# A change to a kernel

A Trainium2 kernel in raw Bass. Each change is traced through the code before it is run; then its result is given, and at the end why.

## The inputs

From the reference program:

~~~python
D_MODEL = 1024
BATCH = 1
SEQ = 512
DEPTH = 2
MIX_WIDTH = D_MODEL
CONV_WIDTH = MIX_WIDTH // 2
CONV_GROUPS = 8
CONV_K = 3
RET_HEADS = 4
RET_WIDTH = MIX_WIDTH - CONV_WIDTH
RET_HEAD_DIM = RET_WIDTH // RET_HEADS
CHUNK = 128
D_FF = 4 * D_MODEL
ROPE_BASE = 10000.0
EPS = 1e-6
N_MOD = 6
IN_SIZES = (CONV_WIDTH, CONV_WIDTH, CONV_WIDTH, RET_WIDTH, RET_WIDTH, RET_WIDTH, RET_WIDTH)
IN_COLS = sum(IN_SIZES)
IN_SPLITS = [int(s) for s in np.cumsum(IN_SIZES)[:-1]]
kernel_name = "hybrid_shortconv_retention_adaln_trunk"
_drawn_inputs = setup_inputs
def setup_inputs(seed: int = 0) -> dict:
    key = jax.random.key(seed)
    ks = jax.random.split(key, 14)
    f32 = jnp.float32
    x = jax.random.normal(ks[0], (BATCH, SEQ, D_MODEL), f32)
    c = jax.random.normal(ks[1], (BATCH, D_MODEL), f32)
    norm1_g = 1.0 + 0.05 * jax.random.normal(ks[2], (DEPTH, D_MODEL), f32)
    w_in = jax.random.normal(ks[3], (DEPTH, D_MODEL, IN_COLS), f32) * D_MODEL ** -0.5
    conv_w = jax.random.normal(ks[4], (DEPTH, CONV_K, CONV_WIDTH), f32) * CONV_K ** -0.5
    ret_norm_g = 1.0 + 0.05 * jax.random.normal(ks[5], (DEPTH, RET_WIDTH), f32)
    w_out = jax.random.normal(ks[6], (DEPTH, MIX_WIDTH, D_MODEL), f32) * MIX_WIDTH ** -0.5
    norm2_g = 1.0 + 0.05 * jax.random.normal(ks[7], (DEPTH, D_MODEL), f32)
    w_up = jax.random.normal(ks[8], (DEPTH, D_MODEL, D_FF), f32) * D_MODEL ** -0.5
    w_down = jax.random.normal(ks[9], (DEPTH, D_FF, D_MODEL), f32) * D_FF ** -0.5
    w_ada = jax.random.normal(ks[10], (DEPTH, D_MODEL, N_MOD * D_MODEL), f32) * (0.5 * D_MODEL ** -0.5)
    b_ada = 0.02 * jax.random.normal(ks[11], (DEPTH, N_MOD * D_MODEL), f32)
    final_g = 1.0 + 0.05 * jax.random.normal(ks[12], (D_MODEL,), f32)
    return {"x": x, "c": c, "norm1_g": norm1_g, "w_in": w_in, "conv_w": conv_w,
            "ret_norm_g": ret_norm_g, "w_out": w_out, "norm2_g": norm2_g,
            "w_up": w_up, "w_down": w_down, "w_ada": w_ada, "b_ada": b_ada,
            "final_g": final_g}
def setup_inputs(seed=0):
    import zlib
    import numpy as np
    out = dict(_drawn_inputs(seed))
    spreads = {}
    factors = {'ret_norm_g': 5.365}
    for name, (base, spread) in spreads.items():
        noise = np.random.default_rng([zlib.crc32(name.encode()), seed]).standard_normal(out[name].shape)
        drawn = base * np.exp(spread * noise) if base else spread * noise
        out[name] = __import__('jax').numpy.asarray(drawn.astype(out[name].dtype))
    for name, factor in factors.items():
        out[name] = (out[name] * factor).astype(out[name].dtype)
    return out
~~~

## The kernel

This version passes the check below. Parts that the changes do not touch are left out, as marked.

~~~python
from contextlib import ExitStack
import concourse.bass as bass
from concourse import mybir
P = 128
D = 1024
T = 512
DEPTH = 2
KT = D // P
HEADS = 4
EPS = 1e-6
SLOTS = 4
UNITS = 100
STEPS = UNITS // SLOTS
MODS = 6 * KT
TOKEN_TILES = T // P
HALVES = (slice(0, T // 2), slice(T // 2, T))
WHOLE = slice(0, T)
HALVES_D = (slice(0, D // 2), slice(D // 2, D))
SQ_MIX, SQ_MLP = 4 + 2 * 4, 6 + 2 * 2
SQ = SQ_MIX + SQ_MLP
FIRST_MODS = 2 * KT
HALF_TILES = 16
U_V, U_QK, U_HEAD, U_OUT = 0, 4, 12, 28
U_UP = (36, 68)
U_DOWN = (52, 84)
EA_QK, EA_HEAD, EA_UP = 0, 8, (16, 32)
EA = 48
ED_HEAD, ED_OUT, ED_DOWN = 0, 8, (20, 28)
ED = 38
XS_H, XS_Y, XS_H2, XS_U = 0, 16, 24, (40, 56)
XS = 72
C_G1, C_G2, C_CONV, C_RET = 0, 8, 16, 28
PARAMS = 32
# ... lines 34 to 36 left out
ALU = mybir.AluOpType
ACT = mybir.ActivationFunctionType
AX_X = mybir.AxisListType.X
def trunk(nc, xT, c_cols, weights, ada, params, bias, final_g, identity, tables, outT):
    with ExitStack() as ctx:
        def sb(name, shape, dt=F32):
            return ctx.enter_context(nc.sbuf_tensor(name, shape, dt))
        def sem(name):
            return ctx.enter_context(nc.semaphore(name))
        arena_at = -(-nc.sbuf_base // 32) * 32
        arena = sb("arena", [P, 16, D])
        over = [arena_at]
        def view(name, shape, dt=F32):
            size = 4
            for n in shape[1:]:
                size *= n
            t = nc.alloc_sbuf_tensor_at(name, shape, dt, offset=over[0])
            over[0] += size
            assert over[0] <= arena_at + 16 * D * 4
            return t
# ... lines 57 to 80 left out
        w_raw = sb("w_raw", [P, SLOTS, D])
        w_hi = sb("w_hi", [P, SLOTS, D], F32R)
        w_lo = sb("w_lo", [P, SLOTS, D], F32R)
        ada_raw = sb("ada_raw", [P, SLOTS, D])
# ... lines 85 to 90 left out
        c_act = sb("c_act", [P, D])
        par = sb("par", [P, DEPTH * PARAMS])
        bia = sb("bia", [P, DEPTH * MODS])
        fin_g = sb("fin_g", [P, KT])
# ... lines 95 to 99 left out
        warm = sb("warm", [P, 1])
        gm = sb("gm", [P, 2, KT])
        eps = sb("eps", [P, 1])
        vsum = sb("vsum", [P, HEADS])
        ones = sb("ones", [P, P])
        mean_d = sb("mean_d", [P, 1])
        mean_e = sb("mean_e", [P, P], F32R)
        buf_a = sb("buf_a", [P, 2, T])
        buf_b = sb("buf_b", [P, 2, T])
        ring = [buf_a[:, 0, :], buf_a[:, 1, :], buf_b[:, 0, :], buf_b[:, 1, :]]
        ssum = sb("ssum", [P, T])
# ... lines 111 to 113 left out
        ps = ctx.enter_context(nc.psum_tensor("ps", [P, 8, T], F32))
        S_BANK = (4, 5, 6, 6)
        S_COL = (0, 0, 0, 256)
        S_AT = (0, 512, 896, 1152)
        STAT, RMS, O = 4, 5, 7
        OUT_BANK = ((6, 7, 0, 1), (2, 3, 6, 7))
        QK_BANK = (6, 7, 2, 3)
        DOWN_BANK = ((2, 3), (6, 7))
        rinv = ps[:, RMS, :]
        c_in, par_in, rope_in, decay_in = sem("c_in"), sem("par_in"), sem("rope_in"), sem("decay_in")
        x_in = [sem(f"x_in{i}") for i in range(2)]
        sh_in = [sem(f"sh_in{i}") for i in range(KT)]
        sc_in = [sem(f"sc_in{i}") for i in range(KT)]
        w_in = [sem(f"w_in{i}") for i in range(SLOTS)]
        ada_in = [sem(f"ada_in{i}") for i in range(SLOTS)]
        consts = sem("consts")
        c_exp, c_step, c_ps, c_ready = sem("c_exp"), sem("c_step"), sem("c_ps"), sem("c_ready")
        w_hi_done = sem("w_hi_done")
        w_lo_done = sem("w_lo_done")
# ... lines 133 to 135 left out
        x_squared, x_added = sem("x_squared"), sem("x_added")
# ... lines 137 to 156 left out
        var_ps, mean_ready = sem("var_ps"), sem("mean_ready")
# ... lines 158 to 162 left out
        def below(value, limit, size=1):
            return nc.s_assert_within(value, 0, limit - size,
                                      skip_runtime_bounds_check_because="under If(l < DEPTH - 1) or If(h < HEADS - 1)")
        @block.sync
        def _(sp):
            def load_weight(l, step, j):
                u = l * UNITS + step * SLOTS + (SLOTS + j)
                sp.wait_ge(w_lo_done, u + 1)
                sp.dma_start(w_raw[:, j, :], weights[bass.ds(below(u, DEPTH * UNITS), 1), :, :].rearrange("a p n -> p (a n)")
                             ).then_inc(w_in[j], 16)
            def load_ada(b, slot, since):
                sp.wait_ge(ada_done, b + (SLOTS - since + 1))
                sp.dma_start(ada_raw[:, slot, :],
                             ada[bass.ds(below(b + FIRST_MODS, DEPTH * MODS), 1), :, :].rearrange("a p n -> p (a n)")
                             ).then_inc(ada_in[slot], 16)
            def load_step(l, step, adas, b, since=SLOTS):
                for j in range(SLOTS):
                    load_weight(l, step, j)
                    for a in range(j * adas // SLOTS, (j + 1) * adas // SLOTS):
                        load_ada(b + a, a % since, since)
            sp.dma_start(c_col[:, 0, :], c_cols).then_inc(c_in, 16)
            sp.dma_start(ident[:], identity).then_inc(c_in, 16)
            for i in range(2):
                sp.dma_start(x[:, 4 * i:4 * i + 4, :], xT[4 * i:4 * i + 4, :, :].rearrange("k p t -> p k t")
                             ).then_inc(x_in[i], 16)
            for i in range(KT):
                sp.dma_start(arena[:, 2 * i, :], ada[2 * i, :, :]).then_inc(sh_in[i], 16)
                sp.dma_start(arena[:, 2 * i + 1, :], ada[2 * i + 1, :, :]).then_inc(sc_in[i], 16)
                if i == 0:
                    sp.dma_start(par[:], params).then_inc(par_in, 16)
                    sp.dma_start(bia[:], bias).then_inc(par_in, 16)
                    sp.dma_start(fin_g[:], final_g).then_inc(par_in, 16)
                    for j in range(SLOTS):
                        sp.dma_start(w_raw[:, j, :], weights[j, :, :]).then_inc(w_in[j], 16)
            with sp.Fori(0, DEPTH) as l:
                b0 = l * MODS
                for j in range(SLOTS):
                    load_weight(l, 0, j)
                with sp.If(l < 1):
                    at = slice(HEADS * T, HEADS * T + 2 * T)
                    sp.dma_start(tab[:, at], tables[:, at]).then_inc(rope_in, 16)
                for j in range(SLOTS):
                    load_ada(b0 + j, j, SLOTS)
                with sp.If(l < 1):
                    at = slice(0, HEADS * T)
                    sp.dma_start(tab[:, at], tables[:, at]).then_inc(decay_in, 16)
                load_step(l, 1, 4, b0 + 4)
                load_step(l, 2, 4, b0 + 8)
# ... lines 211 to 230 left out
            for half, at in enumerate(HALVES):
                for k in range(0, KT, 2):
                    sp.wait_ge(out_ready, half * KT + k + 2)
                    sp.dma_start(outT[k:k + 2, :, at].rearrange("k p t -> p k t"), x[:, k:k + 2, at]
                                 ).then_inc(out_done, 16)
            sp.wait_ge(out_done, 16 * KT)
        @block.tensor
        def _(pe):
            def three(bank, j, k, hi, lo, first, last, at=WHOLE):
                out, hi, lo = ps[:, bank, at], hi[:, at], lo[:, at]
                wh, wl = w_hi[:, j, k * P:(k + 1) * P], w_lo[:, j, k * P:(k + 1) * P]
                nc.tensor.matmul(out, wh, hi, start=first, stop=False, skip_group_check=True)
                nc.tensor.matmul(out, wh, lo, start=False, stop=False, skip_group_check=True)
                return nc.tensor.matmul(out, wl, hi, start=False, stop=last, skip_group_check=True)
            def unit(u, j, bank, hi, lo, k0=0, first=True, last=True):
                pe.wait_ge(w_lo_done, u + (SLOTS + 1))
                for k in range(KT):
                    mm = three(bank, j, k, hi[:, k0 + k, :], lo[:, k0 + k, :], first and k == 0, last and k == KT - 1)
                mm.then_inc(pe_unit, 1)
            def unit_half(j, bank, half, hi, lo, k0=0, first=True, last=True):
                for k in range(KT):
                    mm = three(bank, j, k, hi[:, k0 + k, :], lo[:, k0 + k, :], first and k == 0, last and k == KT - 1,
                               HALVES[half])
                if half:
                    mm.then_inc(pe_unit, 1)
                elif last:
                    mm.then_inc(pe_half, 1)
            def mean_squares(n, half, added, tiles=2):
                pe.wait_ge(ssum_added, added + 2)
                for t in range(half * 2, half * 2 + tiles):
                    mm = nc.tensor.matmul(ps[:, STAT, t:t + 1], ssum[:, t * P:(t + 1) * P], mean_d[:],
                                          start=True, stop=True, skip_group_check=True)
                mm.then_inc(stat_ps, 1)
            def spread(n, half, at):
                pe.wait_ge(norm_r, n * 4 + half * 2)
                nc.tensor.matmul(ps[:, RMS, at], ones[:], ssum[:, at], start=True, stop=True).then_inc(rinv_ps, 1)
            def v_tile(k, t, units, start, last):
                a, b = units
                out = ps[:, t, a * P:b * P].rearrange("p (a n) -> p a n", n=P)
                hh, hl = h_hi[:, k, t * P:(t + 1) * P], h_lo[:, k, t * P:(t + 1) * P]
                wh, wl = w_hi[:, a:b, k * P:(k + 1) * P], w_lo[:, a:b, k * P:(k + 1) * P]
                nc.tensor.matmul(out, hh, wh, start=start, stop=False, skip_group_check=True)
                nc.tensor.matmul(out, hh, wl, start=False, stop=False, skip_group_check=True)
                return nc.tensor.matmul(out, hl, wh, start=False, stop=last, skip_group_check=True)
            def v_end(k0, tiles, xs=None):
                for units in ((0, 2), (2, 4)):
                    for k in range(k0, KT):
                        if xs is not None and units[0] == 0:
                            pe.wait_ge(xs_lo, xs + (k + 1))
                        for t in tiles:
                            mm = v_tile(k, t, units, False, k == KT - 1)
                            if k == KT - 1 and t < 3 and units[0]:
                                mm.then_inc(v_ready, 1)
                    mm.then_inc(pe_unit, 2)
# ... lines 285 to 306 left out
            def first_step(u, xs, n, added):
                def product(half, j, k):
                    return three(j, j, k, h_hi[:, k, :], h_lo[:, k, :], half == 0 and k == 0, k == KT - 1, HALVES[half])
                for j in range(2):
                    pe.wait_ge(w_lo_done, u + (j + SLOTS + 1))
                    for k in range(4):
                        if j == 0:
# ... lines 314 to 320 left out
                for j in (2, 3):
                    pe.wait_ge(w_lo_done, u + (j + SLOTS + 1))
                    for k in range(KT):
                        product(0, j, k)
# ... lines 325 to 333 left out
                        if j == 0:
                            pe.wait_ge(xs_lo, xs + (KT + k + 1))
                        mm = product(1, j, k)
                    mm.then_inc(pe_unit, 1)
            pe.sem_inc(pe_unit, SLOTS)
            pe.sem_inc(o_ps, 1)
            pe.wait_ge(consts, 1)
            for i in range(2):
                pe.wait_ge(c_step, 4 + i)
                nc.tensor.matmul(ps[:, i, :], ones[:], ada_raw[:, 0, i * T:(i + 1) * T], start=True, stop=True
                                 ).then_inc(c_ps, 1)
            pe.wait_ge(x_added, KT - 1)
            mean_squares(0, 0, 0, TOKEN_TILES)
            spread(0, 1, WHOLE)
            pe.wait_ge(c_ready, 2)
            pe.wait_ge(mean_ready, 1)
            for k in range(KT):
                pe.wait_ge(xs_lo, 2 * k + 2)
                if k == 0:
                    for units in ((0, 2), (2, 4)):
                        for j in range(*units):
                            pe.wait_ge(w_lo_done, j + SLOTS + 1)
                        for t in range(TOKEN_TILES):
                            v_tile(0, t, units, units[0] == 0, False)
                elif k < KT - 1:
                    for t in range(TOKEN_TILES):
                        v_tile(k, t, (0, SLOTS), False, False)
            v_end(KT - 1, range(TOKEN_TILES))
            with pe.Fori(0, DEPTH) as l:
                u0, ea, ed, xs = l * UNITS, l * EA, l * ED, l * XS
                for j in range(2 * SLOTS):
                    if j in (2, 3):
                        pe.wait_ge(v_centered, l * TOKEN_TILES + j)
                    elif j >= SLOTS:
                        pe.wait_ge(evac_act, ea + (EA_QK + j - SLOTS + 1))
                    unit(u0 + (U_QK + j), j % SLOTS, QK_BANK[j % SLOTS], h_hi, h_lo)
                with pe.Fori(0, HEADS) as h:
# ... lines 371 to 384 left out
                    nc.tensor.matmul(ps[:, S_BANK[3], S_COL[3]:S_COL[3] + P], k_last[:],
                                     qkT[:, bass.ds(h * 2, 1), 3 * P:T].rearrange("p a t -> p (a t)"),
                                     start=False, stop=True, skip_group_check=True).then_inc(s_ps, 1)
                    pe.wait_ge(evac_act, ea + h * 2 + EA_HEAD)
                    unit(uh + 1, 1, 1, h_hi, h_lo)
# ... lines 390 to 400 left out
                    nc.tensor.matmul(ps[:, STAT, :], mean_e[:], osq_hi[:], start=True, stop=False)
                    nc.tensor.matmul(ps[:, STAT, :], mean_e[:], osq_lo[:], start=False, stop=True).then_inc(var_ps, 1)
                    pe.wait_ge(evac_dve, ed + h * 2 + 2)
                    unit(uh + 3, 3, 3, h_hi, h_lo)
# ... lines 405 to 463 left out
        def _(act):
            def split_hi(l, step, j):
                u = l * UNITS + step * SLOTS + (SLOTS + j)
                act.wait_ge(w_in[j], (l * STEPS + step) * 16 + 32)
                act.wait_ge(pe_unit, u + 1)
                nc.scalar.copy(w_hi[:, j, :], w_raw[:, j, :]).then_inc(w_hi_done, 1)
            def pe_has(l, u):
                act.wait_ge(pe_unit, l * UNITS + u + (SLOTS + 1))
            def qk_high(l, h):
                act.wait_ge(rope_done, l * 8 + h * 2 + 4)
                nc.scalar.copy(q_hi[:], qkT[:, bass.ds(h * 2, 1), :].rearrange("p a t -> p (a t)"))
                nc.scalar.copy(k_hi[:], qkT[:, bass.ds(h * 2 + 1, 1), :].rearrange("p a t -> p (a t)")
                               ).then_inc(qk_hi_done, 1)
            def norm_root(n, half, tiles=2):
                act.wait_ge(stat_ps, n * 2 + half)
                t = slice(half * 2, half * 2 + 2) if tiles == 2 else slice(0, tiles)
                nc.scalar.activation(std[:, t], ps[:, STAT, t], ACT.Sqrt, bias=eps[:, 0:1]).then_inc(norm_std, 1)
            def high(n, which, half, k):
                shift = 2 * k if which == 0 else M_SH2 + k
                act.wait_ge(xr_ready, n * 16 + (half * KT + k - 7))
                nc.scalar.activation(h_hi[:, k, HALVES[half]], ring[k % 4][:, HALVES[half]], ACT.Identity,
                                     bias=mod[:, shift:shift + 1]).then_inc(xs_hi, 1)
            def square(added, s, xk, at=WHOLE):
                act.wait_ge(ssum_added, added + s + 1)
                nc.scalar.activation(buf_a[:, s % 2, at], xk, ACT.Square).then_inc(sq_ready, 1)
            def between(l, step, n, which, squares):
                def tiles(*ks):
                    for k in ks:
                        high(n, which, 0, k)
# ... lines 493 to 503 left out
                squares(3)
                tiles(7)
                split_hi(l, step, 3)
                norm_root(n, 1)
                for k in range(KT):
                    high(n, which, 1, k)
            act.sem_inc(std_ready, 1)
            act.wait_ge(c_in, 32)
            nc.scalar.activation(c_col[:, 1, :], c_col[:, 0, :], ACT.Exp, scale=-1.0).then_inc(c_exp, 1)
            for m in range(KT):
                act.wait_ge(x_in[m // 4], 16)
                if m >= 4:
                    act.wait_ge(x_added, max(m - 4, 1))
                nc.scalar.activation(ring[m % 4], x[:, m, :], ACT.Square).then_inc(x_squared, 1)
                if m in (1, 3):
                    half = HALVES_D[m // 2]
                    act.wait_ge(c_ps, m // 2 + 1)
                    nc.scalar.copy(c_act[:, half], ps[:, m // 2, :]).then_inc(c_ready, 1)
            act.wait_ge(consts, 1)
            nc.scalar.activation(mean_e[:], ones[:], ACT.Copy, scale=1.0 / P).then_inc(mean_ready, 1)
            nc.scalar.activation(warm[:], eps[:], ACT.Sqrt)
            def first_split(j):
                act.wait_ge(w_in[j], 16)
                nc.scalar.copy(w_hi[:, j, :], w_raw[:, j, :]).then_inc(w_hi_done, 1)
            def first_shift(k):
                act.wait_ge(sh_product, k + 1)
                nc.scalar.activation(arena[:, 2 * k, :], arena[:, 2 * k, :], ACT.Identity,
                                     accum_out=sh_sum[:, k:k + 1]).then_inc(sh_summed, 1)
                act.wait_ge(sh_summed, k + 1)
                nc.scalar.activation(mod[:, 2 * k:2 * k + 1], sh_sum[:, k:k + 1], ACT.Identity,
                                     bias=bia[:, 2 * k:2 * k + 1]).then_inc(sh_ready, 1)
            def first_high(k):
                act.wait_ge(xr_ready, k + 1)
                act.wait_ge(sh_ready, k + 1)
                nc.scalar.activation(h_hi[:, k, :], ring[k % 4], ACT.Identity, bias=mod[:, 2 * k:2 * k + 1]
                                     ).then_inc(xs_hi, 2)
            first_split(0)
            norm_root(0, 1, TOKEN_TILES)
            first_split(1)
            act.wait_ge(par_in, 48)
            first_shift(0)
            first_split(2)
            first_high(0)
            first_split(3)
            for k in range(1, KT):
                first_shift(k)
                first_high(k)
            with act.Fori(0, DEPTH) as l:
                for j in range(SLOTS):
                    split_hi(l, 0, j)
                for i in range(2):
                    for j in range(SLOTS):
                        bank = QK_BANK[j]
                        pe_has(l, i * 4 + (U_QK + j))
                        act.wait_ge(rope_done, l * 8 + i * 4 + (j + 1))
                        nc.scalar.copy(buf_b[0:64, j % 2, :], ps[64:128, bank, :])
                        nc.scalar.copy(buf_b[64:128, j % 2, :], ps[0:64, bank, :])
                        nc.scalar.copy(buf_a[:, j % 2, :], ps[:, bank, :]).then_inc(evac_act, 1)
                        split_hi(l, i + 1, j)
                        if i == 1 and j == 1:
                            qk_high(l, 0)
                with act.Fori(0, HEADS) as h:
                    n = l * HEADS + h
                    pe_has(l, h * 4 + U_HEAD)
                    nc.scalar.activation(egr[:], ps[:, 0, :], ACT.Exp, scale=-1.0)
                    nc.scalar.copy(gr[:], ps[:, 0, :]).then_inc(evac_act, 1)
                    split_hi(l, h + 3, 0)
                    pe_has(l, h * 4 + (U_HEAD + 1))
                    nc.scalar.copy(cc, ps[:, 1, :]).then_inc(evac_act, 1)
                    split_hi(l, h + 3, 1)
                    act.wait_ge(rope_done, l * 8 + 10)
                    act.wait_ge(o_ps, n + 2)
                    nc.scalar.activation(buf_a[:, 0, :], ps[:, O, :], ACT.Square).then_inc(osq_ready, 1)
                    act.wait_ge(osq_ready, n + 1)
                    nc.scalar.copy(osq_hi[:], buf_a[:, 0, :]).then_inc(osq_hi_done, 1)
                    split_hi(l, h + 3, 2)
                    act.wait_ge(var_ps, n + 1)
                    nc.scalar.activation(buf_a[:, 1, :], ps[:, STAT, :], ACT.Sqrt, bias=eps[:, 0:1]).then_inc(std_ready, 1)
                    with act.If(h < HEADS - 1):
                        qk_high(l, below(h + 1, HEADS))
                    act.wait_ge(evac_dve, l * ED + h * 2 + (ED_HEAD + 4))
                    nc.scalar.copy(y_hi[:, bass.ds(h * 2, 1), :].rearrange("p a t -> p (a t)"), conv).then_inc(xs_hi, 1)
                    act.wait_ge(gate_step, n * 3 + 3)
                    nc.scalar.copy(y_hi[:, bass.ds(h * 2 + 1, 1), :].rearrange("p a t -> p (a t)"), buf_b[:, 1, :]
# ... lines 588 to 594 left out
                def out_square(half, j):
                    act.wait_ge(evac_dve, l * ED + (2 + ED_OUT + (half + 1) * SLOTS + j + 1))
                    square(added, (half + 1) * SLOTS + j, x[:, SLOTS + j, HALVES[half]], HALVES[half])
# ... lines 598 to 622 left out
                def down_square(half, m):
                    act.wait_ge(evac_dve, l * ED + (2 + ED_DOWN[1] + 6 + half * 2 + m + 1))
                    square(added, 6 + half * 2 + m, x[:, 6 + m, HALVES[half]], HALVES[half])
# ... lines 626 to 635 left out
        def _(dve):
            def split_lo(l, step, j):
                dve.wait_ge(w_hi_done, l * UNITS + step * SLOTS + (SLOTS + j + 1))
                nc.vector.tensor_tensor(w_lo[:, j, :], w_raw[:, j, :], w_hi[:, j, :].bitcast(F32), ALU.subtract
                                        ).then_inc(w_lo_done, 1)
            def pe_has(l, u):
                dve.wait_ge(pe_unit, l * UNITS + u + (SLOTS + 1))
            def reduce_ada(use, slot, j, pair):
                dve.wait_ge(ada_in[slot], use * 16 + 16)
                if j == 0:
                    dve.wait_ge(mod_added, pair + KT)
                nc.vector.tensor_tensor_reduce(out=ada_raw[:, slot, :], in0=ada_raw[:, slot, :], in1=c_act[:],
                                               scale=1.0, scalar=0.0, op0=ALU.mult, op1=ALU.add,
                                               accum_out=ada_sum[:, j:j + 1]).then_inc(ada_done, 1)
            def add_bias(pair, col):
                dve.wait_ge(ada_done, pair * 2 + (SLOTS + 2))
                nc.vector.tensor_tensor(mod[:, bass.ds(col, 2)], ada_sum[:],
                                        bia[:, bass.ds(below(pair * 2 + FIRST_MODS, DEPTH * MODS, 2), 2)],
                                        ALU.add).then_inc(mod_added, 1)
            def early_ada(l, b):
                pair = l * (MODS // 2) + b // 2
                reduce_ada(l * (4 if b % SLOTS >= 2 else 20) + b // SLOTS, b % SLOTS, b % 2, pair)
                if b % 2:
                    add_bias(pair, FIRST_MODS + b - 1)
            def ada_pair(l, p, col, j, later=False):
                if isinstance(p, int) and p == 11:
                    reduce_ada(l * 4 + 3, 2 + j, j, l * (MODS // 2) + p)
                else:
                    reduce_ada(l * 20 + p - (4 if later else 3), j, j, l * (MODS // 2) + p)
                if j:
                    add_bias(l * (MODS // 2) + p, col)
            def xs_low(l, i, out, full, hi):
                dve.wait_ge(xs_hi, l * XS + i + 1)
                nc.vector.tensor_tensor(out, full, hi.bitcast(F32), ALU.subtract).then_inc(xs_lo, 1)
            def norm_scale(n, half, tiles=2):
                t0 = half * 2 if tiles == 2 else 0
                dve.wait_ge(norm_std, n * 2 + half)
                nc.vector.reciprocal(rstd[:, t0:t0 + tiles], std[:, t0:t0 + tiles]).then_inc(norm_r, 1)
                dve.wait_ge(norm_r, n * 4 + (half * 2 - 1))
                nc.vector.tensor_tensor(ssum[:, t0 * P:(t0 + tiles) * P].rearrange("p (a b) -> p a b", b=P),
                                        ident[:].unsqueeze(1).to_broadcast([P, tiles, P]),
                                        rstd[:, t0:t0 + tiles].unsqueeze(2).to_broadcast([P, tiles, P]), ALU.mult
                                        ).then_inc(norm_r, 1)
            def norm_gain(n, which, scale, g):
                nc.vector.scalar_tensor_tensor(out=gm[:, which, :], in0=scale, scalar=1.0, in1=g,
                                               op0=ALU.add, op1=ALU.mult).then_inc(gm_ready, 1)
            def product(xs, n, which, half, k):
                if k == 0:
                    dve.wait_ge(gm_ready, n + (KT - 1) + 1)
                    dve.wait_ge(rinv_ps, n * 2 + half)
                if k >= 4:
                    dve.wait_ge(xs_lo, xs + (half * KT + k - 3))
                at = HALVES[half]
                nc.vector.scalar_tensor_tensor(out=ring[k % 4][:, at], in0=x[:, k, at], scalar=gm[:, which, k:k + 1],
                                               in1=rinv[:, at], op0=ALU.mult, op1=ALU.mult).then_inc(xr_ready, 1)
            def low(xs, which, half, k):
                shift = 2 * k if which == 0 else M_SH2 + k
                at = HALVES[half]
                dve.wait_ge(xs_hi, xs + (half * KT + k + 1))
                nc.vector.scalar_tensor_tensor(out=h_lo[:, k, at], in0=ring[k % 4][:, at],
                                               scalar=mod[:, shift:shift + 1], in1=h_hi[:, k, at].bitcast(F32),
                                               op0=ALU.add, op1=ALU.subtract).then_inc(xs_lo, 1)
            def between(l, step, xs, n, which, rest):
                def tiles(half, *ks):
                    for k in ks:
                        if k < KT:
                            product(xs, n, which, half, k)
                        if k:
                            low(xs, which, half, k - 1)
# ... lines 705 to 719 left out
            def final(half):
                at = HALVES[half]
                dve.wait_ge(rinv_ps, 4 * DEPTH + half)
                for k in range(KT):
                    nc.vector.scalar_tensor_tensor(out=x[:, k, at], in0=x[:, k, at], scalar=fin_g[:, k:k + 1],
                                                   in1=rinv[:, at], op0=ALU.mult, op1=ALU.mult).then_inc(out_ready, 1)
            def qk_low(l, h):
                dve.wait_ge(qk_hi_done, l * HEADS + h + 1)
                nc.vector.tensor_tensor(q_lo[:], qkT[:, bass.ds(h * 2, 1), :].rearrange("p a t -> p (a t)"),
                                        q_hi[:].bitcast(F32), ALU.subtract)
                nc.vector.tensor_tensor(k_lo[:], qkT[:, bass.ds(h * 2 + 1, 1), :].rearrange("p a t -> p (a t)"),
                                        k_hi[:].bitcast(F32), ALU.subtract).then_inc(qk_split, 1)
            def center_v(l, i, t):
                if t < 3:
                    dve.wait_ge(v_ready, l * 3 + (t + 1))
                else:
                    pe_has(l, U_V + 3)
                dve.wait_ge(v_centered, l * TOKEN_TILES + (i + 1))
                vp = ps[:, t, :].rearrange("p (h e) -> p h e", e=P)
                nc.vector.tensor_reduce(vsum[:], vp, AX_X, ALU.add).then_inc(v_summed, 1)
                dve.wait_ge(v_summed, l * TOKEN_TILES + (i + 1))
                nc.vector.scalar_tensor_tensor(
                    out=v_tok[:, :, t * P:(t + 1) * P], in0=vsum[:].unsqueeze(2).to_broadcast([P, HEADS, P]),
                    scalar=-1.0 / P, in1=vp, op0=ALU.mult, op1=ALU.add).then_inc(v_centered, 1)
            def residual(m, bank, gate_col, at=WHOLE):
                xm = x[:, bass.ds(m, 1), at].rearrange("p a t -> p (a t)")
                nc.vector.scalar_tensor_tensor(out=xm, in0=ps[:, bank, at], scalar=mod[:, bass.ds(m + gate_col, 1)],
                                               in1=xm, op0=ALU.mult, op1=ALU.add).then_inc(evac_dve, 1)
            dve.sem_inc(w_lo_done, SLOTS)
            dve.sem_inc(ada_done, SLOTS)
# ... lines 750 to 755 left out
            nc.vector.memset(mean_d[:], 1.0 / D)
            nc.vector.memset(ones[:], 1.0).then_inc(consts, 1)
            dve.wait_ge(c_exp, 1)
            nc.vector.tensor_scalar(c_col[:, 1, :], c_col[:, 1, :], 1.0, None, ALU.add).then_inc(c_step, 1)
            dve.wait_ge(c_step, 1)
            nc.vector.reciprocal(c_col[:, 1, :], c_col[:, 1, :]).then_inc(c_step, 1)
# ... lines 762 to 765 left out
                at = slice(i * TOKEN_TILES, (i + 1) * TOKEN_TILES)
                nc.vector.tensor_tensor(ada_raw[:, 0, HALVES_D[i]].rearrange("p (a b) -> p a b", b=P),
                                        ident[:].unsqueeze(1).to_broadcast([P, KT // 2, P]),
                                        c_col[:, 1, at].unsqueeze(2).to_broadcast([P, KT // 2, P]), ALU.mult
                                        ).then_inc(c_step, 1)
            for m in range(1, KT):
                dve.wait_ge(x_squared, m + 1)
                if m > 1:
                    dve.wait_ge(x_added, m - 1)
                nc.vector.tensor_tensor(ssum[:], ring[0] if m == 1 else ssum[:], ring[m % 4], ALU.add
                                        ).then_inc(x_added, 1)
            dve.wait_ge(par_in, 48)
            nc.vector.tensor_scalar(sc_bias[:], bia[:, 1:2 * KT:2], 1.0, None, ALU.add).then_inc(sc_summed, 1)
            dve.wait_ge(c_ready, 2)
            def first_scale(k):
                dve.wait_ge(sc_in[k], 16)
                nc.vector.tensor_tensor_reduce(out=arena[:, 2 * k + 1, :], in0=arena[:, 2 * k + 1, :], in1=c_act[:],
                                               scale=1.0, scalar=0.0, op0=ALU.mult, op1=ALU.add,
                                               accum_out=sc_sum[:, k:k + 1]).then_inc(sc_summed, 1)
            def first_gain(k):
                dve.wait_ge(sc_summed, k + 2)
                nc.vector.scalar_tensor_tensor(out=gm[:, 0, k:k + 1], in0=sc_sum[:, k:k + 1], scalar=sc_bias[:, k:k + 1],
                                               in1=par[:, C_G1 + k:C_G1 + k + 1], op0=ALU.add, op1=ALU.mult
                                               ).then_inc(gm_ready, 1)
            def first_product(k):
                if k == 0:
                    dve.wait_ge(rinv_ps, 1)
                if k >= 4:
                    dve.wait_ge(xs_lo, 2 * k - 6)
                dve.wait_ge(gm_ready, k + 1)
                nc.vector.scalar_tensor_tensor(out=ring[k % 4], in0=x[:, k, :], scalar=gm[:, 0, k:k + 1],
                                               in1=rinv, op0=ALU.mult, op1=ALU.mult).then_inc(xr_ready, 1)
            def first_low(k):
                dve.wait_ge(xs_hi, 2 * k + 2)
                nc.vector.scalar_tensor_tensor(out=h_lo[:, k, :], in0=ring[k % 4], scalar=mod[:, 2 * k:2 * k + 1],
                                               in1=h_hi[:, k, :].bitcast(F32), op0=ALU.add, op1=ALU.subtract
                                               ).then_inc(xs_lo, 2)
            first_scale(0)
            for j in range(SLOTS):
                if j == 1:
                    norm_scale(0, 1, TOKEN_TILES)
                if j == 2:
                    first_gain(0)
                    first_product(0)
                dve.wait_ge(w_hi_done, j + 1)
                nc.vector.tensor_tensor(w_lo[:, j, :], w_raw[:, j, :], w_hi[:, j, :].bitcast(F32), ALU.subtract
                                        ).then_inc(w_lo_done, 1)
                if j == 2:
                    first_low(0)
            for k in range(1, KT):
                first_scale(k)
                first_gain(k)
                if k > 1:
                    first_low(k - 1)
                first_product(k)
            first_low(KT - 1)
            with dve.Fori(0, DEPTH) as l:
                split_lo(l, 0, 0)
                split_lo(l, 0, 1)
                for i in range(2):
                    center_v(l, i, 2 + i)
                    split_lo(l, 0, 2 + i)
                center_v(l, 2, 0)
                center_v(l, 3, 1)
                for j in range(SLOTS):
# ... lines 831 to 840 left out
                with dve.Fori(0, HEADS) as h:
# ... lines 842 to 859 left out
                    dve.wait_ge(conv_step, n * 3 + 1)
                    nc.vector.tensor_tensor(z[:, 2:T + 2], ps[:, 2, :], cc, ALU.mult).then_inc(evac_dve, 1)
                    split_lo(l, h + 3, 2)
                    tap = [par[:, bass.ds(l * PARAMS + h * 3 + (C_CONV + t), 1)] for t in range(3)]
# ... lines 864 to 899 left out
                def out_rest(j):
                    pe_has(l, U_OUT + SLOTS + j)
                    residual(SLOTS + j, OUT_BANK[1][j], M_GATE1, HALVES[1])
# ... lines 903 to 943 left out
                        def down_rest(j):
                            if j % 2:
                                m = j // 2
                                pe_has(l, U_DOWN[1] + 13 + 2 * m)
                                residual(6 + m, DOWN_BANK[1][m], M_GATE2, HALVES[1])
# ... lines 949 to 961 left out
        def _(pool):
            def clear_sum(n):
                pool.wait_ge(rinv_ps, n * 2 - 1)
                zero = z[:, 0:1].to_broadcast([P, T])
                nc.gpsimd.tensor_tensor(ssum[:], zero, zero, ALU.add).then_inc(ssum_clear, 1)
            def add_square(n, added, s, slot, at=WHOLE):
                pool.wait_ge(sq_ready, added + s + 1)
                pool.wait_ge(ssum_clear, n)
                pool.wait_ge(ssum_added, added + s + 2)
                nc.gpsimd.tensor_tensor(ssum[:, at], ssum[:, at], buf_a[:, slot, at], ALU.add).then_inc(ssum_added, 1)
            def split_lo(l, step, j):
                pool.wait_ge(w_hi_done, l * UNITS + step * SLOTS + (SLOTS + j + 1))
                nc.gpsimd.tensor_tensor(w_lo[:, j, :], w_raw[:, j, :], w_hi[:, j, :].bitcast(F32), ALU.subtract
                                        ).then_inc(w_lo_done, 1)
            pool.sem_inc(ssum_added, 2)
            pool.sem_inc(rope_done, 2)
            pool.wait_ge(c_ready, 2)
            for k in range(KT):
                pool.wait_ge(sh_in[k], 16)
                nc.gpsimd.tensor_tensor(arena[:, 2 * k, :], arena[:, 2 * k, :], c_act[:], ALU.mult
                                        ).then_inc(sh_product, 1)
            pool.wait_ge(rope_in, 16)
            with pool.Fori(0, DEPTH) as l:
                def current(h, n, roped):
                    zero = z[:, 0:1].to_broadcast([P, T])
                    pool.wait_ge(rope_done, l * 8 + roped)
                    pool.wait_ge(o_ps, n + 1)
                    nc.gpsimd.tensor_tensor(k_last[:], qkT[:, bass.ds(h * 2 + 1, 1), 3 * P:T].rearrange("p a t -> p (a t)"),
                                            z[:, 0:1].to_broadcast([P, P]), ALU.add)
                    pool.wait_ge(v_centered, n + 2)
                    nc.gpsimd.tensor_tensor(v_cur[:], v_tok[:, bass.ds(h, 1), :].rearrange("p a t -> p (a t)"),
                                            zero, ALU.add).then_inc(cur_ready, 1)
                for j in range(2 * SLOTS):
                    a, b = buf_a[:, j % 2, :], buf_b[:, j % 2, :]
                    pool.wait_ge(evac_act, l * EA + (EA_QK + j + 1))
                    nc.gpsimd.tensor_tensor(a, a, cos, ALU.mult)
                    nc.gpsimd.tensor_tensor(b, b, sin, ALU.mult).then_inc(rope_step, 1)
                    pool.wait_ge(rope_step, l * 8 + (j + 1))
                    nc.gpsimd.tensor_tensor(qkT[:, j, :], a, b, ALU.add).then_inc(rope_done, 1)
                    if j == 5:
                        current(0, l * HEADS, 4)
# ... lines 1003 to 1005 left out
                for s in range(SQ_MIX):
                    if s == 8:
                        pool.wait_ge(w_lo_done, l * UNITS + (8 * SLOTS + 2 * SLOTS + 1))
                        split_lo(l, 8, 1)
                    add_square(l * 2 + 1, l * SQ, s, s % 2, WHOLE if s < SLOTS else HALVES[s // SLOTS - 1])
                for half in range(2):
                    with pool.Fori(0, 4) as i:
                        for j in range(SLOTS):
                            pool.wait_ge(evac_act, l * EA + i * 4 + (EA_UP[half] + j + 1))
                            pool.wait_ge(xs_lo, l * XS + i * 4 + (XS_U[half] + j - 1))
                            nc.gpsimd.tensor_tensor(buf_b[:, j % 2, :], buf_a[:, j % 2, :], buf_a[:, j % 2, :], ALU.mult
                                                    ).then_inc(rsq_ready, 1)
# ... lines 1018 to 1035 left out
    half = P // 2
# ... lines 1037 to 1043 left out
def columns(w):
    k, n = w.shape
    return w.reshape(k // P, P, n // P, P).transpose(2, 0, 1, 3)
def weight_stream(w_in, w_out, w_up, w_down):
    import numpy as np
    units = []
# ... lines 1050 to 1060 left out
        for half in range(2):
# ... lines 1062 to 1070 left out
def kernel(x, c, norm1_g, w_in, conv_w, ret_norm_g, w_out, norm2_g, w_up, w_down, w_ada, b_ada, final_g):
# ... lines 1072 to 1075 left out
    params = []
# ... lines 1077 to 1094 left out
    aps = {k: nc.dram_tensor(k, v.shape, mybir.dt.from_np(v.dtype), kind="ExternalInput").ap()
           for k, v in arrays.items()}
    outT = nc.dram_tensor("outT", (KT, P, T), F32, kind="ExternalOutput").ap()
# ... lines 1098 to 1101 left out
~~~

## The check

Each version is built for the chip and then run in the instruction-level simulator with its race detector on. The run must end, and the outputs must be finite and agree with the reference within bounds. A version can fail by a data race, a semaphore race, a deadlock, NaN or inf, wrong values, a read of memory that it has not written, or a refusal by the build. The simulator fills memory that was never written with NaN and refuses most reads of bytes that still belong to an earlier tile.

## Change 1, to the kernel above

~~~diff
--- before.py
+++ after.py
@@ -120,6 +120,8 @@
         QK_BANK = (6, 7, 2, 3)
         DOWN_BANK = ((2, 3), (6, 7))
         rinv = ps[:, RMS, :]
+        c_row = ps[:, 6:8, :].rearrange("p a t -> p (a t)")
+        squared = [ps[:, i, :] for i in range(4)]
         c_in, par_in, rope_in, decay_in = sem("c_in"), sem("par_in"), sem("rope_in"), sem("decay_in")
         x_in = [sem(f"x_in{i}") for i in range(2)]
         sh_in = [sem(f"sh_in{i}") for i in range(KT)]
@@ -185,15 +187,15 @@
             for i in range(2):
                 sp.dma_start(x[:, 4 * i:4 * i + 4, :], xT[4 * i:4 * i + 4, :, :].rearrange("k p t -> p k t")
                              ).then_inc(x_in[i], 16)
+            for j in range(SLOTS):
+                sp.dma_start(w_raw[:, j, :], weights[j, :, :]).then_inc(w_in[j], 16)
+            sp.dma_start(par[:], params).then_inc(par_in, 16)
+            sp.dma_start(bia[:], bias).then_inc(par_in, 16)
+            sp.dma_start(fin_g[:], final_g).then_inc(par_in, 16)
             for i in range(KT):
                 sp.dma_start(arena[:, 2 * i, :], ada[2 * i, :, :]).then_inc(sh_in[i], 16)
                 sp.dma_start(arena[:, 2 * i + 1, :], ada[2 * i + 1, :, :]).then_inc(sc_in[i], 16)
-                if i == 0:
-                    sp.dma_start(par[:], params).then_inc(par_in, 16)
-                    sp.dma_start(bia[:], bias).then_inc(par_in, 16)
-                    sp.dma_start(fin_g[:], final_g).then_inc(par_in, 16)
-                    for j in range(SLOTS):
-                        sp.dma_start(w_raw[:, j, :], weights[j, :, :]).then_inc(w_in[j], 16)
+            sp.wait_ge(w_lo_done, 2 * SLOTS)
             with sp.Fori(0, DEPTH) as l:
                 b0 = l * MODS
                 for j in range(SLOTS):
@@ -340,24 +342,19 @@
             pe.wait_ge(consts, 1)
             for i in range(2):
                 pe.wait_ge(c_step, 4 + i)
-                nc.tensor.matmul(ps[:, i, :], ones[:], ada_raw[:, 0, i * T:(i + 1) * T], start=True, stop=True
+                nc.tensor.matmul(ps[:, 6 + i, :], ones[:], ada_raw[:, 0, i * T:(i + 1) * T], start=True, stop=True
                                  ).then_inc(c_ps, 1)
             pe.wait_ge(x_added, KT - 1)
             mean_squares(0, 0, 0, TOKEN_TILES)
             spread(0, 1, WHOLE)
             pe.wait_ge(c_ready, 2)
             pe.wait_ge(mean_ready, 1)
+            pe.wait_ge(w_lo_done, 2 * SLOTS)
             for k in range(KT):
                 pe.wait_ge(xs_lo, 2 * k + 2)
-                if k == 0:
-                    for units in ((0, 2), (2, 4)):
-                        for j in range(*units):
-                            pe.wait_ge(w_lo_done, j + SLOTS + 1)
-                        for t in range(TOKEN_TILES):
-                            v_tile(0, t, units, units[0] == 0, False)
-                elif k < KT - 1:
+                if k < KT - 1:
                     for t in range(TOKEN_TILES):
-                        v_tile(k, t, (0, SLOTS), False, False)
+                        v_tile(k, t, (0, SLOTS), k == 0, False)
             v_end(KT - 1, range(TOKEN_TILES))
             with pe.Fori(0, DEPTH) as l:
                 u0, ea, ed, xs = l * UNITS, l * EA, l * ED, l * XS
@@ -510,18 +507,14 @@
             act.sem_inc(std_ready, 1)
             act.wait_ge(c_in, 32)
             nc.scalar.activation(c_col[:, 1, :], c_col[:, 0, :], ACT.Exp, scale=-1.0).then_inc(c_exp, 1)
+            act.wait_ge(consts, 1)
+            nc.scalar.activation(warm[:], eps[:], ACT.Sqrt)
+            nc.scalar.activation(mean_e[:], ones[:], ACT.Copy, scale=1.0 / P).then_inc(mean_ready, 1)
             for m in range(KT):
                 act.wait_ge(x_in[m // 4], 16)
                 if m >= 4:
                     act.wait_ge(x_added, max(m - 4, 1))
-                nc.scalar.activation(ring[m % 4], x[:, m, :], ACT.Square).then_inc(x_squared, 1)
-                if m in (1, 3):
-                    half = HALVES_D[m // 2]
-                    act.wait_ge(c_ps, m // 2 + 1)
-                    nc.scalar.copy(c_act[:, half], ps[:, m // 2, :]).then_inc(c_ready, 1)
-            act.wait_ge(consts, 1)
-            nc.scalar.activation(mean_e[:], ones[:], ACT.Copy, scale=1.0 / P).then_inc(mean_ready, 1)
-            nc.scalar.activation(warm[:], eps[:], ACT.Sqrt)
+                nc.scalar.activation(squared[m % 4] if m else ssum[:], x[:, m, :], ACT.Square).then_inc(x_squared, 1)
             def first_split(j):
                 act.wait_ge(w_in[j], 16)
                 nc.scalar.copy(w_hi[:, j, :], w_raw[:, j, :]).then_inc(w_hi_done, 1)
@@ -538,14 +531,15 @@
                 nc.scalar.activation(h_hi[:, k, :], ring[k % 4], ACT.Identity, bias=mod[:, 2 * k:2 * k + 1]
                                      ).then_inc(xs_hi, 2)
             first_split(0)
+            first_split(1)
             norm_root(0, 1, TOKEN_TILES)
-            first_split(1)
+            first_split(2)
+            first_split(3)
+            for i in range(2):
+                act.wait_ge(c_ps, i + 1)
+                nc.scalar.copy(c_act[:, HALVES_D[i]], ps[:, 6 + i, :]).then_inc(c_ready, 1)
             act.wait_ge(par_in, 48)
-            first_shift(0)
-            first_split(2)
-            first_high(0)
-            first_split(3)
-            for k in range(1, KT):
+            for k in range(KT):
                 first_shift(k)
                 first_high(k)
             with act.Fori(0, DEPTH) as l:
@@ -772,14 +766,14 @@
                 dve.wait_ge(x_squared, m + 1)
                 if m > 1:
                     dve.wait_ge(x_added, m - 1)
-                nc.vector.tensor_tensor(ssum[:], ring[0] if m == 1 else ssum[:], ring[m % 4], ALU.add
+                nc.vector.tensor_tensor(ssum[:], ssum[:], squared[m % 4], ALU.add
                                         ).then_inc(x_added, 1)
             dve.wait_ge(par_in, 48)
             nc.vector.tensor_scalar(sc_bias[:], bia[:, 1:2 * KT:2], 1.0, None, ALU.add).then_inc(sc_summed, 1)
-            dve.wait_ge(c_ready, 2)
+            dve.wait_ge(c_ps, 2)
             def first_scale(k):
                 dve.wait_ge(sc_in[k], 16)
-                nc.vector.tensor_tensor_reduce(out=arena[:, 2 * k + 1, :], in0=arena[:, 2 * k + 1, :], in1=c_act[:],
+                nc.vector.tensor_tensor_reduce(out=arena[:, 2 * k + 1, :], in0=arena[:, 2 * k + 1, :], in1=c_row,
                                                scale=1.0, scalar=0.0, op0=ALU.mult, op1=ALU.add,
                                                accum_out=sc_sum[:, k:k + 1]).then_inc(sc_summed, 1)
             def first_gain(k):
@@ -800,25 +794,23 @@
                 nc.vector.scalar_tensor_tensor(out=h_lo[:, k, :], in0=ring[k % 4], scalar=mod[:, 2 * k:2 * k + 1],
                                                in1=h_hi[:, k, :].bitcast(F32), op0=ALU.add, op1=ALU.subtract
                                                ).then_inc(xs_lo, 2)
-            first_scale(0)
-            for j in range(SLOTS):
-                if j == 1:
-                    norm_scale(0, 1, TOKEN_TILES)
-                if j == 2:
-                    first_gain(0)
-                    first_product(0)
+            def first_split(j):
                 dve.wait_ge(w_hi_done, j + 1)
                 nc.vector.tensor_tensor(w_lo[:, j, :], w_raw[:, j, :], w_hi[:, j, :].bitcast(F32), ALU.subtract
                                         ).then_inc(w_lo_done, 1)
-                if j == 2:
-                    first_low(0)
-            for k in range(1, KT):
-                first_scale(k)
-                first_gain(k)
-                if k > 1:
-                    first_low(k - 1)
+            first_split(0)
+            norm_scale(0, 1, TOKEN_TILES)
+            first_scale(0)
+            first_gain(0)
+            first_split(3)
+            first_scale(1)
+            first_gain(1)
+            for k in range(KT):
                 first_product(k)
-            first_low(KT - 1)
+                if k + 2 < KT:
+                    first_scale(k + 2)
+                    first_gain(k + 2)
+                first_low(k)
             with dve.Fori(0, DEPTH) as l:
                 split_lo(l, 0, 0)
                 split_lo(l, 0, 1)
@@ -975,6 +967,10 @@
                                         ).then_inc(w_lo_done, 1)
             pool.sem_inc(ssum_added, 2)
             pool.sem_inc(rope_done, 2)
+            for j in (1, 2):
+                pool.wait_ge(w_hi_done, j + 1)
+                nc.gpsimd.tensor_tensor(w_lo[:, j, :], w_raw[:, j, :], w_hi[:, j, :].bitcast(F32), ALU.subtract
+                                        ).then_inc(w_lo_done, 1)
             pool.wait_ge(c_ready, 2)
             for k in range(KT):
                 pool.wait_ge(sh_in[k], 16)
~~~

### Trace

**Step 1. Hunks in order.**
- Names: `c_row` views PSUM banks 6 and 7 as [128, 1024]. `squared` is banks 0 to 3.
- Sync: the `w_raw`, `par`, `bia` and `fin_g` loads move ahead of the `arena` loads. `sp.wait_ge(w_lo_done, 2 * SLOTS)` is added before the loop.
- PE: the row broadcast of c goes to banks 6 and 7. One wait for 8 on `w_lo_done` replaces four. The k = 0 V product covers all four units with `start` true.
- ACT: `warm` and `mean_e` move up. Squares go to `ssum` (m = 0), then to `squared`. The `c_act` copies move after the four splits.
- DVE: the sum reads `squared`. The `c_ready` wait becomes `c_ps`. `first_scale` reads `c_row`. Splits 1 and 2 leave, and the order of scale, gain, product and low changes.
- Pool: splits 1 and 2 arrive before its `c_ready` wait.

**Step 2. The squares.** ACT writes m = 0 to `ssum`, then m = 1 to 7 to banks 1, 2, 3, 0, 1, 2, 3. DVE's first add waits `x_squared` ≥ 2, so both `ssum` and bank 1 are written. The m = 2 add waits `x_added` ≥ 1, and the m = 7 add waits for 6.

Can ACT overwrite a bank still being read? At m = 4 bank 0 is fresh. At m = 5 bank 1 was read by the add that makes `x_added` 1, and the wait is max(1, 1) = 1. At m = 6 it is 2 for bank 2, and at m = 7 it is 3 for bank 3. Each count matches. Each add has one PSUM input beside `ssum`, within the Trainium skill's PSUM limit for VectorE. ACT writes fp32, which is also legal.

**Step 3. PE taking banks 0 to 3.** `v_tile` writes them after `pe.wait_ge(x_added, KT - 1)`, which is 7, the last add. The adds being finished, no DVE read remains. With `k == 0` as `start`, the first matmul writes 4 × 128 = 512 columns, one bank, and clears the written bits. The two that follow for that tile accumulate. k = 1 to 6 accumulate, and `v_end(7, ...)` finishes with `start` false. The data ACT left in these banks is overwritten, not added to.

**Step 4. `w_lo_done` with two incrementing engines.** `dve.sem_inc(w_lo_done, SLOTS)` gives 4. DVE's splits 0 and 3 give two, Pool's 1 and 2 give two, total 8. Could a wait for 5, 6 or 7 be met by the wrong engine's increment? In the prologue PE waits only for 8. Sync's `load_weight(0, 0, j)` waits for 5 + j, but only after its new wait for 8. At 8 all four increments and the initial 4 are needed.

Can a ninth increment come too soon? The in-loop `split_lo(0, 0, 0)` waits `w_hi_done` ≥ 5, from `split_hi`, which waits `w_in[0]` ≥ 32, from a reload issued after Sync saw 8. The ninth is behind that wait. PE's first unit, `unit(4, 0, ...)`, waits for 9. That semaphore closes.

**Step 5. Slots and ada_raw.** The reload of `w_raw[:, j]` follows 8, so both the ACT and the lo reads are over. `load_ada(b0, 0, ...)` overwrites `ada_raw[:, 0]`, which PE reads as the diagonal, while `ada_done` is already 4 and its wait for 1 holds nothing. What orders it? Sync's 8 includes DVE's split 0, which follows `dve.wait_ge(c_ps, 2)`. PE's reads are complete by then.

**Step 6. The missing `c_ready` wait on DVE.** `reduce_ada` in the loop reads `c_act`, written by ACT. Does DVE still follow the copies? `first_low(0)` waits `xs_hi` ≥ 2, from `first_high(0)`, after `sh_ready`, after `sh_product`, which Pool raises only after `pool.wait_ge(c_ready, 2)`. The chain passes through both copies.

**Step 7. Deadlock.** ACT's splits need only `w_in`. `norm_root(0, 1, 4)` waits `stat_ps` ≥ 1, which PE raises after `x_added` 7. `consts` is raised before DVE waits `c_exp`, so ACT's earlier wait is safe. DVE's split 0 needs ACT's first split, already issued before `norm_root`. `norm_scale` raises `norm_r` to 2, PE's `spread` raises `rinv_ps` to 1, and only then does PE wait `c_ready`. ACT gives that after split 3, with `c_ps` at 2 long before. Pool needs `w_hi_done` 2 and 3, then `c_ready`. DVE's split 3 waits 4. No edge returns.

In the new loop, `first_product(0)` needs `gm_ready` 1 and `rinv_ps` 1. `first_low(0)` needs ACT, which needs only `xr_ready` 1 and Pool. For k = 4 the product waits `xs_lo` ≥ 2, already reached at low(0). For k = 7 it waits 8, reached at low(3). Gains: gain(0) waits `sc_summed` ≥ 2, being `sc_bias` and scale(0). In the trip k = 5, gain(7) waits 9. All are met on DVE's own queue before their consumers. The `ring` slots are no longer used for squares, so product(0) to product(3) meet no old readers.

**Step 8. `c_row` as operand.** DVE reads 1024 contiguous fp32 across banks 6 and 7. The Trainium skill's advanced page states that one instruction may read several PSUM banks. The bytes come from two PE matmuls, and `dve.wait_ge(c_ps, 2)` covers both. `in0` is SBUF, so there is one PSUM input.

When are banks 6 and 7 reused? PE's first QK unit writes bank 6 after `v_end` waits `xs_lo` ≥ 16. That follows `first_low(7)`, after scale(7), whose completion gain(7) waited for. ACT's copies end at `c_ready` 2, awaited by PE. No write meets a read.

**Step 9. Two readers of banks 6 and 7.** May ACT's copies to `c_act` run while DVE's `first_scale(0)` or `first_scale(1)` reads the same banks? Yes: DVE waits only on `c_ps` and ACT only on `c_ps`, and nothing orders the pair. The Trainium skill's PSUM page says simultaneous reads by two engines of one bank and quadrant raise a collision on the chip. The values are not changed by either access, so as a memory hazard there is no writer. Whether the simulator's detector counts a read against a read is not shown by the printed lines. This remains the exposed point.

**Step 10. Remaining places.** `norm_scale` overwrites `ssum` after `norm_std`, after PE's reads. `mean_e` is ready before PE waits `mean_ready`. Pool's new splits write separate `w_lo` slots, partition for partition. The arena sources and `par` counts are unchanged, 48 being all three loads. The left-out lines 762 to 765 hold part of the `c_step` sequence, which the diff leaves alone.

**Step 11. Forecast.** Counts, lifetimes and values hold throughout. The riskiest new access is `c_row`: its writes are closed by `dve.wait_ge(c_ps, 2)` and its reuse by `pe.wait_ge(xs_lo, 2 * k + 2)`. The unordered pair of reads would be the first fault if the check flags reads against reads. A pass is expected, with a bank conflict as the alternative.

Verdict before the run: it passes the check (chance of passing: 72 in 100).

### Result

The version failed with a data race.

~~~text
PsumBankConflict: PSUM bank conflict (core 0): DVE READ(ps) and the earlier Activation READ(ps) both use PSUM bank 6, partitions 0-31, and nothing orders them: the earlier instruction is Activation instruction #17 and engine DVE is only synchronized with Activation instructions through #14.
Prior Instruction I-3011 : ACT TensorCopy wait:S[c_ps]>=1 out=[dt.float32@c_act_set:[[1024, 128], [1, 512]]] in=[dt.float32@ps_set+3072:[[4096, 128], [1, 512]]]  update:S[c_ready]++1
Current Instruction I-4139 : DVE TENSOR_TENSOR_REDUCE wait:S[sc_in0]>=16 out=[dt.float32@arena_set+1024:[[16384, 128], [1, 1024]], dt.float32@sc_sum_set:[[8, 128], [1, 1]]] in=[dt.float32@arena_set+1024:[[16384, 128], [1, 1024]], dt.float32@ps_set+3072:[[4096, 128], [1, 1024]], 0, 1] isa_opcode=174 verify=True op_name=TENSOR_TENSOR_REDUCE rd1_en=True subdim=0 shape=CustomDveShape.TTSS imm2=0.0 row=1 perf_max=0 stateful=False 
~~~

## Trying a fix

Step 9 found this fault. Activation instruction #17, `I-3011`, is the bank 6 copy into `c_act`. DVE's `I-4139` is `first_scale(0)`, ordered only through Activation #14. A wait for both copies through `c_ready` has to precede DVE's first use of `c_row`.

~~~diff
--- before.py
+++ after.py
@@ -801,4 +801,5 @@
             first_split(0)
             norm_scale(0, 1, TOKEN_TILES)
+            dve.wait_ge(c_ready, 2)
             first_scale(0)
             first_gain(0)
~~~

`c_ready` reaches 2 after both ACT copies, so every `c_row` read follows them in banks 6 and 7. ACT reaches the copies through `w_in`, `stat_ps` and `c_ps` alone; DVE has already issued the adds behind `stat_ps`, so no deadlock arises. No count changes. `first_split(3)` moves behind the copies, which need only ACT's part of it. The remaining risk is a second bank or semaphore fault that the first report hid, such as on `w_lo_done` with its two writers. Chance of passing: 85 in 100.

The patched version passed the check.

The run confirms that the check accepts the copies before `first_scale(0)`; the patched version was not run on a chip. The patch cures the fault and gives up overlapping `first_scale(0)` with ACT's splits 2 and 3, and the first three scales with the copies. The forecast's "through `w_in`, `stat_ps` and `c_ps` alone" is false: the earlier squares also wait on `x_in` and `x_added`, and before them stand `c_in` and `consts`. No other printed place needs the mend.

## Why change 1 failed

Two engines may not read one PSUM bank and quadrant unless something orders them, and a common wait on the producer orders neither reader against the other. The rule comes from the Trainium skill's PSUM page, which measures ScalarE reads against VectorE reads as `PSUM_COLLISION`, with mostly wrong data, when they overlap in time. Before the change `first_scale` read `c_act` in SBUF, behind `dve.wait_ge(c_ready, 2)`. Overlap in this kernel was not run on a chip.

The trace in hindsight. Step 9 named the right pair, then argued "The values are not changed by either access, so as a memory hazard there is no writer", and left the checker's rule open. The PSUM page says that colliding readers mostly get wrong data, and the result counts two reads as a data race. Step 11 ranked this pair, left open by the printed waits on every schedule, below a pass.

The protection to miss was the `c_ready` wait that the change dropped. Step 6 tested its loss only for `c_act`'s contents, not for the PSUM banks that `first_scale` had newly come to read. The patched version puts that wait back, later in DVE's queue.

Step 8 contains a slip: `v_end` is called without `xs` and waits on nothing. The wait for 16 is `pe.wait_ge(xs_lo, 2 * k + 2)` at k = 7, in the loop before it. Its conclusion stands. Step 9's list of exposed reads is one short: `first_scale(2)` comes before `first_low(0)` in DVE's queue, so it was unordered against the copies too.

To carry over. When a change makes ScalarE and VectorE both read one PSUM bank and quadrant, require waits that order one read after the other, directly or through a chain of other engines; a shared wait on the TensorE producer does not order them, and two reads already conflict.
